# A change to a kernel

A Trainium2 kernel in raw Bass. Each change is traced through the code before it is run; then its result is given, and at the end why.

## The inputs

From the reference program:

~~~python
D_MODEL = 1024
BATCH = 1
SEQ = 512
DEPTH = 1
CHUNK = 64
Q_BLOCK = 128
DA_HEADS = 4
DA_HEAD_DIM = 64
DA_WIDTH = DA_HEADS * 2 * DA_HEAD_DIM
SB_HEADS = 8
SB_HEAD_DIM = 64
SB_WIDTH = SB_HEADS * SB_HEAD_DIM
MIX_WIDTH = DA_WIDTH + SB_WIDTH
IN_WIDTH = 3 * DA_WIDTH + 3 * SB_WIDTH
REL_BUCKETS = 32
REL_MAX_DIST = 128
N_GROUPS = 4
EXPERTS_PER_GROUP = 8
N_EXPERTS = N_GROUPS * EXPERTS_PER_GROUP
TOP_K = 2
EXPERT_HIDDEN = 512
MOE_BLOCK = 256
EPS = 1e-6
CTX_LEN = 256
GRID_W = 64
FOURIER_GROUPS = 4
FOURIER_GROUP_DIM = 128
FOURIER_WIDTH = FOURIER_GROUPS * FOURIER_GROUP_DIM
MLA_HEADS = 8
QK_NOPE_DIM = 64
QK_ROPE_DIM = 32
V_HEAD_DIM = 64
Q_LORA_RANK = 256
KV_LORA_RANK = 128
MIX_WIDTH_2 = FOURIER_WIDTH + MLA_HEADS * V_HEAD_DIM
KV_COL = FOURIER_WIDTH + Q_LORA_RANK
IN_WIDTH_2 = FOURIER_WIDTH + Q_LORA_RANK + KV_LORA_RANK + QK_ROPE_DIM
D_FF = -(-8 * D_MODEL // (3 * 256)) * 256
ROPE_BASE = 10000.0
NORM_EPS = 1e-6
_drawn_inputs = setup_inputs
def setup_inputs(seed=0):
    out = dict(first_inputs(seed))
    for name, value in second_inputs(seed + 1).items():
        if name != "x":
            out[name + "_2"] = value
    return out
def setup_inputs(seed=0):
    import zlib
    import numpy as np
    out = dict(_drawn_inputs(seed))
    spreads = {}
    factors = {'qn_g': 2.677,
     'kn_g': 3.153,
     'lam_q1': 62.068,
     'sb_out_g': 2.824,
     'b_router_g': 53.608,
     'b_router_e': 6.544,
     'ctx_2': 3.155,
     'g_q_a_2': 8.0,
     'g_kv_a_2': 2.978,
     'lam_k2': 2.77,
     'subln_g': 4.071,
     'g_ffn': 2.86,
     'b_ada_2': 3.83,
     'g_post_mix_2': 4.877,
     'g_pre_ffn_2': 3.261,
     'g_post_ffn_2': 4.54}
    for name, (base, spread) in spreads.items():
        noise = np.random.default_rng([zlib.crc32(name.encode()), seed]).standard_normal(out[name].shape)
        drawn = base * np.exp(spread * noise) if base else spread * noise
        out[name] = __import__('jax').numpy.asarray(drawn.astype(out[name].dtype))
    for name, factor in factors.items():
        out[name] = (out[name] * factor).astype(out[name].dtype)
    return out
~~~

## The kernel

This version passes the check below. Parts that the changes do not touch are left out, as marked.

~~~python
from contextlib import ExitStack
import numpy as np
import concourse.bass as bass
from concourse import mybir
F32 = mybir.dt.float32
F32R = mybir.dt.float32r
SBUF_BYTES = 229376
I32 = mybir.dt.int32
ALU = mybir.AluOpType
ACT = mybir.ActivationFunctionType
AX = mybir.AxisListType.X
EPS = 1e-6
NSLOT = 5
SLOT = 4096
CAP = 64
NE = 32
# ... lines 17 to 26 left out
class Steps:
    def __init__(self, e, sem):
        self.e, self.sem, self.n = e, sem, 0
    def __call__(self, ins):
        self.n += 1
        ins.then_inc(self.sem, 1)
        self.e.wait_ge(self.sem, self.n)
def bc(a, n):
    return a.unsqueeze(len(a.shape)).to_broadcast(list(a.shape) + [n])
# ... lines 36 to 39 left out
def mm(e, o, l, r, first, last):
    return e.matmul(o, l, r, start=first, stop=last, skip_group_check=True)
# ... lines 42 to 53 left out
def body(nc, ctx, I, out):
# ... lines 55 to 62 left out
    def sem(name):
        return ctx.enter_context(nc.semaphore(name))
    ring = sb("ring", [128, NSLOT, SLOT])
    X = sb("X", [128, 4, 1024])
    B1 = sb("B1", [128, 4096])
    B23 = sb("B23", [128, 12288])
    B2, B3 = B23[:, 0:4096], B23[:, 4096:12288]
    TO = sb("TO", [128, 4096])
    TMP = sb("TMP", [128, 4096])
    CST = sb("CST", [128, C_END])
    PRM = sb("PRM", [128, N_PARAM + 320])
    LW = sb("LW", [128, 512])
    SMI = sb("SMI", [128, 28], I32)
    MISC = sb("MISC", [128, 448])
    MORE = sb("MORE", [128, SLOT])
    ps = ctx.enter_context(nc.psum_tensor("ps", [128, 8, 512], F32))
    psf = ps[:, :, :].rearrange("p b n -> p (b n)")
    P = [ps[:, b, :] for b in range(8)]
# ... lines 81 to 84 left out
    ident = CST[:, C_ID:C_ID + 128]
    blk = CST[:, C_BLK:C_BLK + 128]
    ones = CST[:, C_ONE:C_ONE + 128]
# ... lines 88 to 106 left out
    bada = prm(48)
# ... lines 108 to 113 left out
    MOD = prm(96).rearrange("p (k r) -> p k r", r=2)
# ... lines 115 to 122 left out
    S = prm(8).rearrange("p (j t) -> p j t", j=2)
# ... lines 124 to 127 left out
    junk, JX = TMP[:, 0:1024], TMP[:, 1024:2048]
    OHB = TMP[0:32, 3072:3712]
    brs = B3[0:4, 6144:6784]
    HH, HL = (again(n, [128, 8, 512], o) for n, o in (("HH", "B23"), ("HL", "TO")))
    dq, dk, sq, sk = (B3[:, 2048 * m:2048 * m + 2048].rearrange("p (m n) -> p m n", m=4) for m in range(4))
    dv = B1[:, 0:2048].rearrange("p (t n) -> p t n", t=4)
# ... lines 134 to 139 stand in the diff
    TB = TO[:, 0:2048].rearrange("p (h n) -> p h n", h=4)
    SSQ = B2[:, 3584:4096]
    OD = TO[:, 2048:4096].rearrange("p (t n) -> p t n", t=4)
# ... lines 143 to 149 stand in the diff
    DA = [(qt, h) for qt in (3, 2, 1, 0) for h in range(4)]
    oT = B3[:, 4096:6144].rearrange("p (m n) -> p m n", m=4)
    LP = [TMP[:, 1280 * k:1280 * k + 1280] for k in range(2)]
    AE = [TMP[:, 2560:3840], ring[:, 4, 2560:3840], ring[:, 0, 0:1280]]
    LH = [again(f"LH{k}", [128, 1280], "ring", SLOT * 4 + 1280 * k) for k in range(2)]
    LL = [again(f"LL{k}", [128, 1280], "TMP", 1280 * k) for k in range(2)]
    TRI = again("TRI", [128, 256], "TMP", 3840)
# ... lines 157 to 167 left out
    LT = TMP[:, 3584:4096]
    OH = [B2[:, 512 * k:512 * k + 512].rearrange("p (t n) -> p t n", t=4) for k in range(2)]
    OHX = B2[:, 1024:1536].rearrange("p (t n) -> p t n", t=4)
    XT = [B2[:, 1536 + 1024 * k:2560 + 1024 * k].rearrange("p (c n) -> p c n", c=8) for k in range(2)]
    SL = TMP[0:64, 0:512]
    HG = [TMP[0:64, 512 + 512 * k:1024 + 512 * k] for k in range(2)]
    HT = [TMP[:, 1536 + 256 * k:1792 + 256 * k].rearrange("p (f n) -> p f n", f=4) for k in range(2)]
    YH, YL = again("YH", [128, 1024], "TMP", 2048), again("YL", [128, 1024], "TMP", 3072)
    XG = B2[:, 0:1024]
    OHT = [again(f"OHT{k}", [128, 512], "B23", 1024 + 2560 * k) for k in range(2)]
    TAB = MISC[:, 0:2 * NCOL].rearrange("p (n w) -> p n w", w=2)
    PAIR = MISC[:, 112:112 + NE].rearrange("p (n w) -> p n w", w=2)
    SRC = MISC[:, 96:112].rearrange("p (t j w) -> p t j w", t=4, j=2)
    gate = SRC[:, :, :, 1].rearrange("p t j -> p j t")
    IDX = SMI[:, 12:28]
    place_of = LW[:, 0:512]
# ... lines 184 to 189 left out
    def tmp(*shape):
        n = int(np.prod(shape))
        w = TMP[:, dat[0]:dat[0] + n]
# ... lines 193 to 203 left out
    WX = [B3[:, 0:4096], B2, ring[:, 3, :]]
    WXU = [w.rearrange("p (w c n) -> p w c n", w=2, c=4) for w in WX[0:2]]
    WX2 = WX[2].rearrange("p (h c n) -> p h c n", h=2, c=4)
    OX = [TMP[:, 256 * j:256 * j + 256].rearrange("p (t n) -> p t n", t=4) for j in range(2)]
    XX = TMP[:, 512:1024].rearrange("p (c n) -> p c n", c=8)
    SX, HX, YX = TMP[0:64, 1024:1536], TMP[0:64, 3584:4096], TMP[:, 2304:2816]
    TX = TMP[:, 2048:2304].rearrange("p (f n) -> p f n", f=4)
# ... lines 211 to 214 left out
    OGX, OGT = TMP[:, 2816:3072].rearrange("p (t n) -> p t n", t=4), TMP[:, 3072:3584]
    jc = TMP[:, 0:1024]
# ... lines 217 to 257 left out
    items, I_PROJ, I_ADA = [], [], {}
# ... lines 259 to 266 left out
        I_ADA[b] = len(items)
        items.append(I["w_ada_2"][b])
    ada_of = {i: b for b, i in I_ADA.items()}
# ... lines 270 to 303 left out
    where, before, landed = [], [], []
# ... lines 305 to 307 left out
    for i in range(len(items)):
# ... lines 309 to 312 left out
        if I_EXP + 9 <= i < iw:
            line_up.sort(key=freed.get)
        if i == LEAVE_TO:
            line_up.remove(NSLOT + 2)
        if i == I_OUT:
            line_up = [where[i1], where[iw], where[i0], 2]
        k = LAST_SLOTS.get(i, line_up[0])
# ... lines 320 to 323 left out
        before.append(max([j for j in range(i) if where[j] == k], default=None))
        where.append(k)
        count[k] += 16
        landed.append(count[k])
    last_in_TO = max(j for j in range(len(items)) if where[j] == NSLOT + 2)
    def slot_at(i, lo, hi):
        k = where[i]
        return ring[:, k, lo:hi] if k < NSLOT else (B3[:, 0:4096], B3[:, 4096:8192], TO, MORE)[k - NSLOT][:, lo:hi]
    def slot(i, n, cols, at=0):
        return slot_at(i, at, at + n * cols).rearrange("p (c n) -> p c n", c=n)
    ADA_DA = {i: 6 + i // 2 for i in range(0, 12, 2)}
    W1, W0 = slot(i1, 8, 416), slot(i0, 8, 512)
    WQ = slot(iw, 2, 768)
# ... lines 337 to 339 left out
    WO2 = [slot(I_OUT + h, 8, 512) for h in range(2)]
    slot_in = [sem(f"slot{k}_in") for k in range(NSLOT + 4)]
    x_in = [sem(f"x{t}_in") for t in range(4)]
    unit0_in = sem("unit0_in")
    prm_in, cst_in, ohb_in, brow_out, tbr_in, zero_out = (
        sem(n) for n in ("prm_in", "cst_in", "ohb_in", "brow_out", "tbr_in", "zero_out"))
    x_sq, xs_act = sem("x_sq"), sem("xs_act")
    eps_set, zero_set, x_rstd, xn_act, xn_dve, qg_set, brow_mm, brow_cp = (
        sem(n) for n in ("eps_set", "zero_set", "x_rstd", "xn_act", "xn_dve", "qg_set", "brow_mm", "brow_cp"))
    xT_mm, hT_hi, hT_lo, proj_hi, proj_lo, proj_mm = (
        sem(n) for n in ("xT_mm", "hT_hi", "hT_lo", "proj_hi", "proj_lo", "proj_mm"))
    dn_act, dn_mm, dqk_out, dv_out, sq_out, sk_out, sv_out = (
        sem(n) for n in ("dn_act", "dn_mm", "dqk_out", "dv_out", "sq_out", "sk_out", "sv_out"))
    tb_set, lam_dot, lam_exp, lam_set, cs_exp, cs_set = (
        sem(n) for n in ("tb_set", "lam_dot", "lam_exp", "lam_set", "cs_exp", "cs_set"))
    da_r, da_q = sem("da_r"), sem("da_q")
# ... lines 356 to 373 stand in the diff
    ctx_in, cr_act, cr_dve, cT_mm, cT_dve = (sem(n) for n in ("ctx_in", "cr_act", "cr_dve", "cT_mm", "cT_dve"))
    cx_mm, cx_act, cx_dve = (sem(n) for n in ("cx_mm", "cx_act", "cx_dve"))
    go_dve, go_pe, go_act, ov_dve, ov_pe, ov_act, ov_wa, ov_wb, ov_w2, ov_step, ov_done = (
        sem(n) for n in ("go_dve", "go_pe", "go_act", "ov_dve", "ov_pe", "ov_act", "ov_wa", "ov_wb", "ov_w2", "ov_step", "ov_done"))
    spent = x_in + [prm_in, cst_in, ohb_in, brow_out, tbr_in, zero_out, eps_set, x_rstd, x_sq, xs_act, xn_act, xn_dve, qg_set, brow_mm, brow_cp,
                    xT_mm, hT_hi, hT_lo, proj_hi, proj_lo, proj_mm, dn_act, dn_mm, dqk_out, dv_out, sq_out, sk_out, sv_out,
                    tb_set, lam_dot, lam_exp, lam_set, cs_exp, cs_set, da_s, da_max, da_exp, da_w, da_q, da_r, da_T, da_wt, da_o, od_out,
                    ada_mm, ada_row, ada_T, ada_mod, tri_set, sb_z, sb_log, sb_relu, sb_lsel, sb_split, sb_s, sb_exp,
                    sb_asel, sb_oT, sbn_act, sbn_mm, sbn_out, od_sq, od_rs, od_nrm, od_T, od_hi, od_lo, so_hi, so_lo, wo_hi, x1,
                    sb_o, wo_lo, wo_mm, h2_sq, h2_rs, h2_T, h2c_act, h2c_dve, lg_mm, lg_cp, lg_T]
# ... lines 384 to 399 left out
    gu_last, last_mm, gf_u = (sem(n) for n in ("gu_last", "last_mm", "gf_u"))
    ws_hi, ws_lo, gu_mm, sg_act, at_dve, as_hi, as_lo, down_mm, gf_act, gf_dve = (
# ... lines 402 to 408 stand in the diff
            return wo_lo, 4 * (j - I_WO) + 4
        if j < I_OUT and j in (i1, iw, i0):
# ... lines 411 to 438 left out
    def sync(e):
        def load(i):
            n = items[i].shape[1:]
            to = slot_at(i, 0, n[0]) if len(n) == 1 else slot_at(i, 0, 4096).rearrange("p (r n) -> p r n", r=2)
            e.dma_start(to, items[i]).then_inc(slot_in[where[i]], 16)
# ... lines 444 to 447 left out
        e.dma_start(slot_at(0, 1024, 4096), items[0][:, 1024:4096]).then_inc(slot_in[where[0]], 16)
        for i in range(1, 4):
            load(i)
        e.wait_ge(brow_cp, 2)
        e.dma_start(bdram, brs).then_inc(brow_out, 16)
# ... lines 453 to 458 stand in the diff
            e.dma_start(TB[:, h, :], bass.AP(tensor=bdram.tensor, offset=640 * h, ap=[[1, 128], [1, 512]])).then_inc(tbr_in, 16)
        e.wait_ge(sb_o, 4)
        e.wait_ge(dn_mm, 8)
        load(I_ADA[8])
        load(I_ADA[9])
        for i in range(I_ADA[10], I_EXP):
            e.wait_ge(*consumed(before[i]))
            load(i)
        load(I_EXP)
        for i in range(I_EXP + 1, I_EXP + 5):
            e.wait_ge(*consumed(before[i]))
# ... lines 470 to 474 left out
        e.wait_ge(lg_mm, 1)
        load(I_EXP + 8)
        e.wait_ge(h2n, 4)
        e.dma_start(xndram.rearrange("(t p) n -> p t n", p=128), xn).then_inc(xn_out, 16)
        for i in range(I_EXP + 9, i0):
# ... lines 480 to 487 left out
            e.wait_ge(*consumed(before[i]))
# ... lines 489 to 496 left out
        e.wait_ge(*consumed(before[i0]))
        load(i0)
        e.wait_ge(tail_mm, 16)
        e.dma_start(TMP[:, 3072:4096], I["ROPE"]).then_inc(rope_in, 16)
        e.wait_ge(*consumed(before[I_OUT]))
# ... lines 502 to 506 left out
        e.wait_ge(*consumed(before[I_OUT + 1]))
# ... lines 508 to 510 left out
        for i in range(I_OUT + 2, len(items)):
            if i == I_OUT + 3:
                e.wait_ge(fi_mm, 4)
            e.wait_ge(*consumed(before[i]))
# ... lines 515 to 518 left out
                e.dma_start(out[0, 128 * k:128 * k + 128, c], X[:, k, c]).then_inc(out_done, 16)
        e.wait_ge(out_done, 16 * 5)
    def gpsimd(e):
# ... lines 522 to 527 stand in the diff
            for g in (2, 1, 0):
                if i < 8:
                    e.wait_ge(sb_relu, 3 * i + 3 - g)
# ... lines 531 to 536 left out
        e.wait_ge(si_set, 1)
        e.wait_ge(gate_set, 2)
        for k in range(4):
# ... lines 540 to 546 stand in the diff
            e.memset(XG, 0.0).then_inc(xg_zero, 1)
            e.wait_ge(xg_zero, p - 1)
            e.indirect_dma_start(out=XG, out_offset=None, in_=xndram, in_offset=bass.IndirectOffsetOnAxis(ap=IDX[:, p:p + 1], axis=0),
# ... lines 550 to 556 left out
    def pe_pass(e):
# ... lines 558 to 560 left out
        e.wait_ge(cm_add, 4 * NE - 8)
# ... lines 562 to 565 left out
        for k in range(4):
            for d in range(2):
                m = mm(e, P[5][64 * d:64 * d + 64, 128 * k:128 * k + 128], OGX[:, k, :], ident, True, True)
# ... lines 569 to 577 left out
        for f in range(4):
            m = e.transpose(P[4][:, 64 * f:64 * f + 64], HX[:, 128 * f:128 * f + 128], ident[0:64, 0:64])
# ... lines 580 to 592 left out
    def tensor(e):
        e.wait_ge(cst_in, 16)
        for k in range(4):
            if k == 2:
                e.wait_ge(xn_act, 1)
            else:
                e.wait_ge(xn_dve, (1, 2, 0, 3)[k])
            for c in range(8):
# ... lines 601 to 620 stand in the diff
        for n in range(16):
            kind, u = n // 4, n % 4
            hi, lo = UH[n % 2][:, :], UL[n % 2][:, :]
            if kind < 2:
                hi, lo = (w.rearrange("p (c n) -> p c n", c=8) for w in (hi, lo))
                if n == 6:
                    e.wait_ge(brow_cp, 2)
                if n == 7:
                    e.wait_ge(sq_out, 4)
                e.wait_ge(proj_lo, n + 1)
# ... lines 631 to 638 stand in the diff
                    e.wait_ge(ohb_in, 16)
                    e.wait_ge(prm_in, 16)
                    mm(e, P[6][0:4, :], RB, OHB[:, 0:512], True, True)
                    mm(e, P[7][0:4, 0:128], RB, OHB[:, 512:640], True, True).then_inc(brow_mm, 1)
            else:
# ... lines 644 to 648 left out
                e.wait_ge(proj_lo, n + 1)
                for k in range(4):
                    if k == 3 and n == 8:
# ... lines 652 to 666 stand in the diff
        def below(i, o, tri, tri_r, d):
            n, k = 512 - 128 * d, i % 2
            if n >= 256:
# ... lines 670 to 680 left out
            m.then_inc(proj_mm, 1)
        def head_norm(j):
# ... lines 683 to 689 stand in the diff
        for i in range(10):
            if i == 1:
# ... lines 692 to 733 left out
            mm(e, P[6 + m // 2], blk, SSQ, True, True).then_inc(sbn_mm, 1)
        def turn_rows(n):
# ... lines 736 to 742 stand in the diff
                t = e.transpose(P[5][:, 128 * m:128 * m + 128], OD[:, qt, 128 * m:128 * m + 128], ident)
            t.then_inc(od_T, 1)
# ... lines 745 to 774 left out
        for i in range(18):
# ... lines 776 to 780 left out
            else:
# ... lines 782 to 786 left out
                for c in range(qt + 1):
                    t = e.transpose(P[4][:, 128 * c:128 * c + 128], E[(i - 2) % 3][0][:, 128 * c:128 * c + 128], ident)
# ... lines 789 to 805 left out
            if i in ADA_DA:
                ada_product(ADA_DA[i])
# ... lines 808 to 826 left out
        for c in range(8):
# ... lines 828 to 831 left out
            t.then_inc(h2_T, 1)
        for c in range(8):
            e.wait_ge((h2c_dve, h2c_act)[c % 2], c // 2 + 1)
            m = mm(e, P[0][64 * (c % 2):64 * (c % 2) + 64, :], WR[:, c, :], h2T[:, c, :], c < 2, c >= 6)
        m.then_inc(lg_mm, 1)
        e.wait_ge(lg_cp, 1)
        for k in range(4):
            t = e.transpose(P[1][:, 128 * k:128 * k + 128], LT[:, 128 * k:128 * k + 128], ident)
        t.then_inc(lg_T, 1)
        idle_products(7)
        e.wait_ge(ms_set, 1)
# ... lines 843 to 847 left out
        m.then_inc(rank_mm, 1)
        idle_products(4)
        def gather(p):
            k = p % 2
            e.wait_ge(oh_set, 3 * p + 3)
            if p == 0:
                e.wait_ge(h2n, 4)
# ... lines 855 to 861 left out
        def turn_in(p):
            e.wait_ge(xg_in, 16 * p - 16)
            e.wait_ge(ga_xt, 2 * p)
            e.wait_ge(cm_add, 8 * (p - 2) if p > 2 else 8)
# ... lines 866 to 870 left out
        def combine(p, k):
            if k == 0:
                e.wait_ge(row_set, p + 1)
                e.wait_ge(yl_set, 2 * p + 2)
            if k == 1 and p >= 1:
                e.wait_ge(cm_add, 8 * p)
                e.wait_ge(ga_xt, min(2 * p + 6, NE))
            if k >= 2:
                e.wait_ge(cm_add, 8 * p + 2 * k - 2)
# ... lines 880 to 882 left out
            m.then_inc(cm_mm, 1)
        def down_pair(p, h):
            i = item_of[2 * p, 2 + h]
            w = slot_at(i, 0, 4096).rearrange("p (r f n) -> p r f n", r=2, f=4)
            e.wait_ge(slot_in[where[i]], landed[i])
# ... lines 888 to 892 left out
        def combine_half(p, h, banks):
            e.wait_ge(row_set, p + 1)
            e.wait_ge(yl_set, 2 * p + h + 1)
            for k, b in enumerate(banks):
                if p == NE // 2 - 1 and h:
                    e.wait_ge(cm_add, 8 * p + k + 1)
# ... lines 899 to 920 left out
        for x in range(NE):
# ... lines 922 to 927 left out
            e.wait_ge(slot_in[where[i]], landed[i])
            for c in range(8):
# ... lines 930 to 933 left out
                if c == 4:
                    e.wait_ge(slot_in[where[j]], landed[j])
# ... lines 936 to 945 left out
            if 2 <= x < NE - 2 and x % 2 == 0:
                if x > 2:
                    e.wait_ge(cm_add, 8 * (x // 2 - 1))
# ... lines 949 to 957 left out
        e.wait_ge(cm_add, 8 * p)
# ... lines 959 to 968 left out
        def turn_x(k):
            b = (6, 0, 4, 6)[k]
            e.wait_ge(xo_act, (4, 8, 11, 14)[k])
            if k == 0:
                e.wait_ge(cm_add, 4 * NE)
# ... lines 974 to 981 left out
        e.wait_ge(slot_in[where[i1]], landed[i1])
        e.wait_ge(cm_add, 4 * NE - 14)
# ... lines 984 to 988 left out
        e.wait_ge(cm_add, 4 * NE - 8)
        down_pair(p, 0)
        e.wait_ge(cx_act, 1)
        mm(e, P[2][:, 256:512], ones, LW[:, 0:256], True, True).then_inc(cx_mm, 1)
# ... lines 993 to 997 left out
        e.wait_ge(slot_in[where[iw]], landed[iw])
# ... lines 999 to 1025 left out
        mm(e, P[6], ones, QSQ[1], False, True).then_inc(qn_mm, 1)
# ... lines 1027 to 1046 left out
        mm(e, P[6], ones, KSQ, True, True).then_inc(kvn_mm, 1)
# ... lines 1048 to 1135 left out
        for i in range(35):
# ... lines 1137 to 1161 left out
            if i in (32, 33):
                h = i - 32
                e.wait_ge(slot_in[where[I_OUT + h]], landed[I_OUT + h])
# ... lines 1165 to 1255 left out
    def scalar(e):
# ... lines 1257 to 1280 left out
        def proj_high(n):
# ... lines 1282 to 1287 left out
            elif u == 0 or n == 1:
                e.wait_ge(slot_in[where[I_PROJ[n // 4]]], landed[I_PROJ[n // 4]])
# ... lines 1290 to 1312 left out
        def logs(i, g):
# ... lines 1314 to 1322 left out
            e.activation(d, d, ACT.Ln, bias=1.0).then_inc(sb_log, 1)
# ... lines 1324 to 1355 left out
        def wo_high(n):
            h, u = WO[n]
            if n % 4 == 0:
                e.wait_ge(slot_in[where[I_WO + h]], landed[I_WO + h])
# ... lines 1360 to 1365 left out
        def so_norm(m):
# ... lines 1367 to 1371 left out
            ln(LW[:, 0:512], P[6 + m // 2], 64).then_inc(sbn_act, 1)
            e.wait_ge(sbn_act, 3 * m + 2)
            rsqrt(LW[:, 0:512]).then_inc(sbn_act, 1)
# ... lines 1375 to 1434 left out
        for k in range(4):
            e.wait_ge(x1, 5 + k)
            e.activation(junk, X[:, k, :], ACT.Square, accum_out=ss[:, k:k + 1]).then_inc(h2_sq, 1)
            e.wait_ge(h2_sq, k + 1)
        ln(rs, ss, 1024).then_inc(h2_rs, 1)
        e.wait_ge(h2_rs, 1)
        rsqrt(rs).then_inc(h2_rs, 1)
        for c in range(1, 8, 2):
            e.wait_ge(h2_T, c + 1)
            e.activation(h2T[:, c, :], P[c], ACT.Identity, scale=g_ffn[:, c:c + 1]).then_inc(h2c_act, 1)
        e.wait_ge(h2_rs, 2)
        for k in range(4):
            e.activation(xn[:, k, :], X[:, k, :], ACT.Identity, scale=rs[:, k:k + 1]).then_inc(h2n, 1)
# ... lines 1448 to 1451 left out
        def y_high(p, h):
            e.wait_ge((dn_half, dn_mm2)[h], p + 1)
            e.activation(YH[:, 512 * h:512 * h + 512], P[6 + h], ACT.Copy, scale=PAIR[:, p, 1:2]).then_inc(yh_set, 1)
        e.wait_ge(si_set, 1)
        for x in range(NE):
# ... lines 1457 to 1469 left out
            if x == 1:
                e.wait_ge(tbl_out, 128)
                for h in range(2):
                    e.dma_start(MISC[64 * h:64 * h + 64, 0:2 * NCOL], tdram.rearrange("(s n) w -> s (n w)", s=CAP)).then_inc(tbl_in, 16)
            if 2 <= x < NE - 2 and x % 2 == 0:
                p = x // 2 - 1
                if p:
                    e.wait_ge(cm_mm, 4 * p)
                else:
                    e.wait_ge(pair_set, 2)
                for h in range(2):
                    y_high(p, h)
        e.wait_ge(cm_mm, 2 * NE - 8)
# ... lines 1483 to 1485 left out
        def turned_rows(k):
            e.wait_ge(xo_T, 2 * k + 2)
            for c in range(4, 8):
                e.activation(hT[:, c, 128 * k:128 * k + 128], P[(7, 1, 5, 7)[k]][:, 128 * c - 512:128 * c - 384], ACT.Identity,
                             scale=Am[:, c, 0:1], bias=MOD[:, c, 0:1]).then_inc(hT_act, 1)
        def row_norm(k):
            n = (0, 4, 8, 11)[k]
            if k < 2:
                e.wait_ge(cm_add, 4 * NE - 3 + k)
# ... lines 1495 to 1503 left out
            e.activation(DR[k], ident, ACT.Identity, scale=rs[:, k:k + 1]).then_inc(xo_act, 1)
# ... lines 1505 to 1509 left out
        e.wait_ge(row_set, p + 1)
        e.activation(LW[:, 0:256], P[2][:, 0:256], ACT.Square).then_inc(cx_act, 1)
        e.wait_ge(slot_in[where[i1]], landed[i1])
# ... lines 1513 to 1517 left out
        ln(LW[:, 256:512], P[2][:, 256:512], 128).then_inc(cx_act, 1)
        e.wait_ge(cx_act, 2)
        rsqrt(LW[:, 256:512]).then_inc(cx_act, 1)
# ... lines 1521 to 1533 left out
        e.wait_ge(slot_in[where[i0]], landed[i0])
# ... lines 1535 to 1625 left out
        def ffn_high(n):
# ... lines 1627 to 1632 left out
            if n % 2 == 0:
                e.wait_ge(slot_in[where[i]], landed[i])
# ... lines 1635 to 1643 left out
        def modulated_half(s):
            r = slice(256 * s, 256 * s + 256)
            for c in range(9):
                if c in (2, 3, 6, 7):
# ... lines 1648 to 1651 left out
                    e.activation(HF[c % 4], P[b][:, 256 * (c % 2):256 * (c % 2) + 256], ACT.Identity,
                                 scale=Af[:, c:c + 1], bias=MOD[:, 24 + c:25 + c, 0]).then_inc(h3_act, 1)
# ... lines 1654 to 1707 left out
        e.activation(rs[:, 3:4], ss_b, ACT.Ln, scale=1.0 / 1024, bias=eps_b).then_inc(gf_act, 1)
        e.wait_ge(gf_act, 12)
        rsqrt(rs[:, 3:4]).then_inc(gf_act, 1)
    def v_pass(e):
        e.wait_ge(go_dve, 1)
        e.sem_clear(go_dve)
        step = Steps(e, ov_step)
        step(e.tensor_scalar(itf, itf, 1.0, None, ALU.add))
        step(e.tensor_scalar(cmpx, incl[0:1, :], itf[0:1, :], None, ALU.is_le))
        step(e.tensor_reduce(cell[:, 0:1], cmpx, AX, ALU.add))
        step(e.tensor_copy(icell, cell))
        step(e.tensor_scalar(basex, itf, -float(CAP), -float(NE * CAP), ALU.mult, ALU.add))
        for j in range(2):
            step(e.scalar_tensor_tensor(out=OX[j], in0=bc(S[:, j, :], CAP), scalar=basex, in1=mid(iota[:, 0:CAP], 4),
                                        op0=ALU.add, op1=ALU.is_equal))
        step(e.tensor_tensor(OGX, OX[0], bc(gate[:, 0, :], CAP), ALU.mult))
        step(e.tensor_tensor(OX[0], OX[0], OX[1], ALU.add))
        step(e.tensor_tensor(OX[1], OX[1], bc(gate[:, 1, :], CAP), ALU.mult))
        e.tensor_tensor(OGX, OGX, OX[1], ALU.add).then_inc(ov_dve, 1)
        e.wait_ge(ov_pe, 1)
        e.tensor_tensor(XX, P[0].rearrange("p (c n) -> p c n", c=8), bc(g_ffn, CAP), ALU.mult).then_inc(ov_dve, 1)
# ... lines 1729 to 1736 left out
    def vector(e):
# ... lines 1738 to 1750 left out
        def proj_low(n):
            w, u = slot(I_PROJ[n // 4], 8, 512), n % 4
            src = w[:, 2 * u:2 * u + 2, :] if n // 4 in (2, 3) else w[:, :, 128 * u:128 * u + 128]
            if n < 4:
                src = slot(I_PROJ[0], 8, 128, 1024 * u)
# ... lines 1756 to 1771 stand in the diff
        e.tensor_scalar(qg, qg, -0.125, None, ALU.mult).then_inc(qg_set, 1)
        for c in range(8):
            e.wait_ge(hT_hi, c + 1)
# ... lines 1775 to 1782 stand in the diff
                e.tensor_scalar(brs[:, 512:640], P[7][0:4, 0:128], -1.0, None, ALU.mult).then_inc(brow_cp, 1)
                for j in range(2):
# ... lines 1785 to 1787 left out
            if n == 1:
# ... lines 1789 to 1794 left out
                step = Steps(e, cs_set)
                step(e.tensor_scalar(ce, ce, 1.0, None, ALU.add))
                step(e.reciprocal(ce, ce))
                step(e.memset(CS, 0.0))
                e.tensor_tensor(CS[:, :, 0:2], cc, ce, ALU.mult).then_inc(cs_set, 1)
                e.tensor_copy(TRI[:, :], CST[:, C_NTRI:C_NTRI + 256]).then_inc(tri_set, 1)
            if 5 <= n <= 8:
                if n == 5:
# ... lines 1803 to 1810 stand in the diff
            e.tensor_copy(dv[:, k, :], P[DV_BANKS[k]]).then_inc(dv_out, 1)
        e.wait_ge(qg_set, 1)
# ... lines 1813 to 1834 left out
        def so_gain(m):
            e.wait_ge(sbn_act, 3 * m + 3)
            times(oT[:, m, :], oT[:, m, :], sbg, LW[:, 0:512], ALU.mult).then_inc(sbn_out, 1)
# ... lines 1838 to 1855 left out
        def wo_low(n):
# ... lines 1857 to 1859 left out
            minus(lo, slot(I_WO + h, 8, 512)[:, 2 * u:2 * u + 2, :], hi).then_inc(wo_lo, 1)
# ... lines 1861 to 1863 left out
        for i in range(17):
# ... lines 1865 to 1873 left out
            if i - 1 in ADA_DA:
                ada_rows(ADA_DA[i - 1])
# ... lines 1876 to 1887 left out
            if i - 1 in ADA_DA:
                ada_cols(ADA_DA[i - 1])
# ... lines 1890 to 1905 left out
        od_low(3)
        for n in range(2, 10):
# ... lines 1908 to 1914 stand in the diff
                step(e.tensor_scalar(Af, MOD[:, 32:40, 0], 1.0, None, ALU.add))
                step(e.tensor_tensor(Af, Af, g_pref, ALU.mult))
                step(e.tensor_tensor(GPm, MOD[:, 16:24, 0], g_post, ALU.mult))
                step(e.tensor_tensor(GPf, MOD[:, 40:48, 0], g_postf, ALU.mult))
# ... lines 1919 to 1924 left out
        for c in range(0, 8, 2):
            e.wait_ge(h2_T, c + 1)
            e.tensor_scalar(h2T[:, c, :], P[c], g_ffn[:, c:c + 1], None, ALU.mult).then_inc(h2c_dve, 1)
        e.wait_ge(lg_mm, 1)
        e.tensor_copy(LT, P[0]).then_inc(lg_cp, 1)
        step = Steps(e, rt_step)
        def tt(o, a, b, op):
            step(e.tensor_tensor(o, a, b, op))
        def red(o, a, op):
            step(e.tensor_reduce(o, a, AX, op))
        def first_max(l, n):
            top, eq, hot, ix = tmp(4), tmp(4, n), tmp(4, n), tmp(4)
            red(top, l, ALU.max)
            tt(eq, l, bc(top, n), ALU.is_equal)
            tt(eq, eq, mid(i99[:, 0:n], 4), ALU.mult)
            red(ix, eq, ALU.min)
            tt(hot, mid(i99[:, 0:n], 4), bc(ix, n), ALU.is_equal)
            return top, hot
        pl = P[1].rearrange("p (t n) -> p t n", t=4)
        e.wait_ge(h2_rs, 2)
        e.wait_ge(lg_T, 1)
        tt(L, pl[:, :, 0:36], bc(rs, 36), ALU.mult)
        tt(L2, pl[:, :, 64:100], bc(rs, 36), ALU.mult)
# ... lines 1948 to 1954 left out
        step(e.scalar_tensor_tensor(out=l8b, in0=oh1, scalar=NEG, in1=l8, op0=ALU.mult, op1=ALU.add))
        top2, oh2 = first_max(l8b, 8)
        for j, hot in enumerate((oh1, oh2)):
            tt(MM[:, j].rearrange("p t (g n) -> p t g n", g=4), hot.unsqueeze(2).to_broadcast([128, 4, 4, 8]), bc(goh, 8), ALU.mult)
        e.tensor_tensor(MS, MM[:, 0], MM[:, 1], ALU.add).then_inc(ms_set, 1)
        ej, wk, rank, S0, cnt, cond = tmp(2, 4), tmp(2, 4, 32), tmp(2, 4), tmp(2, 4), tmp(32), tmp(2, 4)
        tt(wk, MM, each(iexp), ALU.mult)
        red(ej, wk, ALU.add)
        step(e.tensor_scalar(S0, ej, float(CAP), None, ALU.mult))
        e.wait_ge(rank_mm, 1)
        tt(wk, MM, P[2][:, 0:128].rearrange("p (t n) -> p t n", t=4).unsqueeze(1).to_broadcast([128, 2, 4, 32]), ALU.mult)
        step(e.tensor_copy(cnt, P[2][:, 128:160]))
# ... lines 1967 to 1974 stand in the diff
                e.wait_ge(ga_mm, 2 * p - 2)
            if p:
                e.wait_ge(oh_set, 3 * p)
            for j, dst in ((0, OH[k]), (1, OHX)):
                e.scalar_tensor_tensor(out=dst, in0=bc((S if p else S0)[:, j, :], 128), scalar=-128.0 * p, in1=mid(iota, 4),
# ... lines 1980 to 1982 left out
        def gathered(p):
# ... lines 1984 to 1986 left out
            for n in range(2):
                e.wait_ge(ga_mm, 2 * p + n + 1)
                e.tensor_tensor(XT[k][:, 4 * n:4 * n + 4, :], P[n].rearrange("p (c n) -> p c n", c=4),
                                bc(g_ffn[:, 4 * n:4 * n + 4], 128), ALU.mult).then_inc(ga_xt, 1)
        one_hot(0)
        gathered(0)
        e.tensor_tensor(eg, lg, bc(gtop, 4), ALU.subtract).then_inc(eg_sub, 1)
# ... lines 1994 to 2002 left out
        e.tensor_copy(SRC[:, :, :, 0], bc(tok, 2)).then_inc(gate_set, 1)
# ... lines 2004 to 2007 left out
        tt(cmp, bc(cnt, 7), mid(thr, 32), ALU.is_gt)
# ... lines 2009 to 2017 left out
        tt(cm, bc(rank, 7), thh.unsqueeze(1).unsqueeze(1).to_broadcast([128, 2, 4, 7]), ALU.is_gt)
# ... lines 2019 to 2022 left out
        step(e.tensor_scalar(cond, tj, 0.5, None, ALU.is_gt))
        tt(ov, ov, cond, ALU.mult)
        tt(ov, ov, ej, ALU.add)
        tt(ov, ov, tj, ALU.subtract)
        step(e.scalar_tensor_tensor(out=S, in0=ov, scalar=float(CAP), in1=rank, op0=ALU.mult, op1=ALU.add))
        step(e.scalar_tensor_tensor(out=wide, in0=rank, scalar=float(NCOL), in1=ov, op0=ALU.mult, op1=ALU.add))
        step(e.scalar_tensor_tensor(out=wide, in0=tj, scalar=float(1 - CAP * NCOL), in1=wide, op0=ALU.mult, op1=ALU.add))
# ... lines 2030 to 2034 left out
        def added(p, k):
            e.wait_ge(cm_mm, 4 * p + k + 1)
            if p:
                e.wait_ge(cm_add, 8 * p - 6 + 2 * k)
            else:
                e.wait_ge(h2n, 4)
            for h in range(2):
                xs = X[:, k, 512 * h:512 * h + 512]
                e.tensor_tensor(xs, P[h if k % 2 else 6 + h], xs, ALU.add).then_inc(cm_add, 1)
        def rows_of(p):
            if p >= 2:
                e.wait_ge(cm_mm, 4 * p - 4)
            e.tensor_scalar(OHT[p % 2][:, :], place_of, PAIR[:, p, 0:1], None, ALU.is_equal).then_inc(row_set, 1)
        def y_low(p, h):
            r = slice(512 * h, 512 * h + 512)
            e.wait_ge(yh_set, 2 * p + h + 1)
            times(YL[:, r], P[6 + h], PAIR[:, p, 1:2], YH[:, r], ALU.subtract).then_inc(yl_set, 1)
        def added_half(p, h, banks):
            for k, b in enumerate(banks):
                e.wait_ge(tail_mm, 8 * (p % 2) + 4 * h + k + 1)
                e.wait_ge(cm_add, 8 * p - 8 + (2 * k + h if p % 2 == 0 else 4 * h + k) + 1)
                xs = X[:, k, 512 * h:512 * h + 512]
                e.tensor_tensor(xs, P[b], xs, ALU.add).then_inc(cm_add, 1)
# ... lines 2058 to 2067 left out
        def ctx_cols(c):
            e.wait_ge(cT_mm, c // 2 + 1)
            for d in range(2):
                e.tensor_scalar(hcT[:, c + d, :], P[5][:, 256 * d:256 * d + 256], Am[:, c + d, 1:2], MOD[:, c + d, 1:2],
                                ALU.mult, ALU.add).then_inc(cT_dve, 1)
        for x in range(NE):
# ... lines 2074 to 2091 left out
            if x == 2:
                e.wait_ge(tbl_in, 32)
                for h in range(2):
# ... lines 2095 to 2101 stand in the diff
                if x > 2:
                    e.wait_ge(cm_mm, 2 * x - 4)
                for h in range(2):
# ... lines 2105 to 2110 left out
        e.wait_ge(cm_mm, 4 * p)
# ... lines 2112 to 2118 left out
        def turned_rows(k):
            e.wait_ge(xo_T, 2 * k + 1)
            for c in range(4):
                e.tensor_scalar(hT[:, c, 128 * k:128 * k + 128], P[(6, 0, 4, 6)[k]][:, 128 * c:128 * c + 128], Am[:, c, 0:1], MOD[:, c, 0:1],
# ... lines 2123 to 2136 left out
        times(KVc, P[2][:, 0:256], kvg, LW[:, 256:512], ALU.mult).then_inc(cx_dve, 1)
# ... lines 2138 to 2142 left out
        for k in (2, 3):
            e.wait_ge(cm_add, 4 * NE - 3 + k)
# ... lines 2145 to 2228 left out
        def row_max(i):
            k, p = i % 3, 2 * (i % 2)
            e.wait_ge(ml_s, i + 1)
            e.tensor_reduce(mx[:, k:k + 1], psf[:, 512 * p:512 * p + 768], AX, ALU.max).then_inc(ml_max, 1)
# ... lines 2233 to 2424 left out
    arrays, I = {}, {}
# ... lines 2426 to 2432 left out
        I[n] = nc.dram_tensor(f"in_{n}", a.shape, mybir.dt.from_np(a.dtype), kind="ExternalInput").ap()
# ... lines 2434 to 2437 left out
~~~

## The check

Each version is built for the chip and then run in the instruction-level simulator with its race detector on. The run must end, and the outputs must be finite and agree with the reference within bounds. A version can fail by a data race, a semaphore race, a deadlock, NaN or inf, wrong values, a read of memory that it has not written, or a refusal by the build. The simulator fills memory that was never written with NaN and refuses most reads of bytes that still belong to an earlier tile. The race detector takes semaphore waits and drains, with what follows from them, as order. Queue order serves between TensorE's matmuls and transposes, except in the row-tile case below; on another engine it does not order a compute instruction's write after an earlier compute instruction's read, whatever the distance. It also counts as data races, when nothing orders them, two engines on one PSUM bank and 32-partition quadrant, reads included; two matmuls from different row tiles of one tiling mode into one bank and quadrant; and two Pool instructions in which different Q7 cores both read or both write the same 16 partitions, the cores being counted from each operand's start partition. A wait on an engine's compute instruction covers its earlier compute instructions. Most reads of SBUF or PSUM bytes last written under another tensor's name are refused, padding included.

## Change 1, to the kernel above

~~~diff
--- before.py
+++ after.py
@@ -134,6 +134,7 @@
     sv = B1[:, 2048:4096].rearrange("p (t n) -> p t n", t=4)
     INIT = B1[0:64, 0:2 * NCOL].rearrange("p (n w) -> p n w", w=2)
     ADA_AT = {1: 0, 4: 1, 6: 2, 9: 3, 11: 4, 13: 5}
+    SUM_AT = {6: 0, 10: 1, 14: 2}
     SK_BANKS, DV_BANKS = (4, 5, 6, 3), (4, 5, 6, 3)
     UH, UL = ([again(f"{n}{k}", [128, 1024], "ring", SLOT * 3 + 2048 * k + a) for k in range(2)] for n, a in (("UH", 0), ("UL", 1024)))
     NORM = [ring[:, 0, 1280:1792], LW[:, 0:512]]
@@ -143,7 +144,8 @@
     CS = MISC[:, 0:256].rearrange("p (k r) -> p k r", r=32)
     lj, jk = MISC[:, 256:320], MISC[:, 320:448]
     ce = small[:, 0:16].rearrange("p (k r) -> p k r", r=2)
-    AD = [TMP[:, 2048 + 512 * g:2560 + 512 * g] for g in range(2)] + [B2[:, 2048 + 512 * g:2560 + 512 * g] for g in range(2)]
+    AC = [MORE[:, 512 * v:512 * v + 512] for v in range(8)]
+    AD = [TMP[:, 2048:2560], None] + [B2[:, 2048 + 512 * g:2560 + 512 * g] for g in range(2)]
     Z0 = small[:, 32:48]
     E = [[TMP[:, 1024 * k + 512 * j:1024 * k + 512 * j + 512] for j in range(2)] for k in range(3)]
     WT = [TMP[:, 3072 + 512 * k:3584 + 512 * k] for k in range(2)]
@@ -356,18 +358,19 @@
     da_s, da_max, da_exp, da_w, da_T, da_wt, da_o, od_out = (
         sem(n) for n in ("da_s", "da_max", "da_exp", "da_w", "da_T", "da_wt", "da_o", "od_out"))
     ada_mm, ada_row, ada_T, ada_mod, mod_set = (sem(n) for n in ("ada_mm", "ada_row", "ada_T", "ada_mod", "mod_set"))
+    ac_pool, ac_dve = sem("ac_pool"), sem("ac_dve")
     tri_set, sb_z, sb_log, sb_relu, sb_lsel, sb_split, sb_s, sb_exp, sb_asel, sb_o, sb_oT = (
         sem(n) for n in ("tri_set", "sb_z", "sb_log", "sb_relu", "sb_lsel", "sb_split", "sb_s", "sb_exp", "sb_asel", "sb_o", "sb_oT"))
     sbn_act, sbn_mm, sbn_out, od_sq, od_rs, od_nrm, od_T, od_hi, od_lo, so_hi, so_lo = (
         sem(n) for n in ("sbn_act", "sbn_mm", "sbn_out", "od_sq", "od_rs", "od_nrm", "od_T", "od_hi", "od_lo", "so_hi", "so_lo"))
     wo_hi, wo_lo, wo_mm, x1 = (sem(n) for n in ("wo_hi", "wo_lo", "wo_mm", "x1"))
-    h2_sq, h2_rs, h2_T, h2c_act, h2c_dve, h2n, lg_mm, lg_cp, lg_T, rt_step, ms_set, rank_mm, s0_set = (
-        sem(n) for n in ("h2_sq", "h2_rs", "h2_T", "h2c_act", "h2c_dve", "h2n", "lg_mm", "lg_cp", "lg_T", "rt_step", "ms_set", "rank_mm", "s0_set"))
+    h2_sq, h2_rs, h2_T, h2c_act, h2c_dve, h2n, lg_mm, lg_cp, lg_T, rt_step, ms_set, rank_mm = (
+        sem(n) for n in ("h2_sq", "h2_rs", "h2_T", "h2c_act", "h2c_dve", "h2n", "lg_mm", "lg_cp", "lg_T", "rt_step", "ms_set", "rank_mm"))
     eg_sub, e2_sub, eg_exp, gate_set, si_set = (sem(n) for n in ("eg_sub", "e2_sub", "eg_exp", "gate_set", "si_set"))
     oh_set, ga_mm, ga_xt, up_mm, up_sl, up_hg, hg_T, ht_cp, dn_mm2, yh_set, yl_set = (
         sem(n) for n in ("oh_set", "ga_mm", "ga_xt", "up_mm", "up_sl", "up_hg", "hg_T", "ht_cp", "down_mm", "yh_set", "yl_set"))
-    tbl_out, tbl_in, idx_set, xn_out, xg_zero, row_set, cm_mm, cm_add = (
-        sem(n) for n in ("tbl_out", "tbl_in", "idx_set", "xn_out", "xg_zero", "row_set", "cm_mm", "cm_add"))
+    tbl_out, tbl_in, xn_out, xg_zero, row_set, cm_mm, cm_add = (
+        sem(n) for n in ("tbl_out", "tbl_in", "xn_out", "xg_zero", "row_set", "cm_mm", "cm_add"))
     xg_in, pair_set = sem("xg_in"), sem("pair_set")
     up_half, dn_half, tail_mm, xo_sq = (sem(n) for n in ("up_half", "dn_half", "tail_mm", "xo_sq"))
     cleared = sem("cleared")
@@ -402,7 +405,8 @@
         next(again_) for n in ("ws_hi", "ws_lo", "gu_mm", "sg_act", "at_dve", "as_hi", "as_lo", "ffn_down_mm", "gf_act", "gf_dve"))
     def consumed(j):
         if j in ada_of:
-            return ada_mm, ada_of[j] + 1
+            b = ada_of[j]
+            return (ac_pool, 15 * b + 15) if b < 4 else (ac_dve, 8 * b + 8) if b < 6 else (ada_mm, b - 2)
         if j < I_WO:
             return proj_lo, 4 * I_PROJ.index(j) + 4
         if j < I_EXP:
@@ -453,6 +457,8 @@
         e.wait_ge(brow_out, 16)
         for i in range(4, I_ADA[8]):
             e.wait_ge(*consumed(before[i]))
+            if ada_of.get(before[i], 6) < 4:
+                e.wait_ge(ac_dve, 8 * ada_of[before[i]] + 8)
             load(i)
         e.wait_ge(proj_mm, 24)
         for h in range(4):
@@ -522,6 +528,16 @@
         e.wait_ge(xT_mm, 8)
         e.memset(INIT[:, :, 0], NOBODY).then_inc(zero_set, 1)
         e.memset(INIT[:, :, 1], 0.0).then_inc(zero_set, 1)
+        e.wait_ge(cs_set, 4)
+        for b in range(4):
+            w, d = slot(I_ADA[b], 8, 512), AC[2 * b]
+            e.wait_ge(slot_in[where[I_ADA[b]]], landed[I_ADA[b]])
+            e.tensor_scalar(d, w[:, 0, :], CS[:, 0, 0:1], None, ALU.mult).then_inc(ac_pool, 1)
+            for c in range(1, 8):
+                e.wait_ge(ac_pool, 15 * b + 2 * c - 1)
+                e.tensor_scalar(LW[:, 0:512], w[:, c, :], CS[:, c, 0:1], None, ALU.mult).then_inc(ac_pool, 1)
+                e.wait_ge(ac_pool, 15 * b + 2 * c)
+                e.tensor_tensor(d, d, LW[:, 0:512], ALU.add).then_inc(ac_pool, 1)
         def select(d):
             return e.affine_select(out=d, in_=d, compare_op=ALU.is_gt, fill=0.0, base=0, pattern=[[1, 128]], channel_multiplier=-1)
         for i in range(9):
@@ -540,7 +556,7 @@
             for j in range(2):
                 e.indirect_dma_start(out=tdram, out_offset=bass.IndirectOffsetOnAxis(ap=SI[:, j, k:k + 1], axis=0),
                                      in_=SRC[:, k, j, :], in_offset=None).then_inc(tbl_out, 16)
-        e.wait_ge(idx_set, 1)
+        e.wait_ge(pair_set, 3)
         e.wait_ge(xn_out, 16)
         for p in range(2, NE // 2):
             e.wait_ge(ga_mm, 2 * p)
@@ -601,20 +617,31 @@
                 t = e.transpose(P[c][:, 128 * k:128 * k + 128], xn[:, k, 128 * c:128 * c + 128], ident)
                 if k == 3:
                     t.then_inc(xT_mm, 1)
+        def ada_sum(g):
+            e.wait_ge(ac_pool, (30, 60, 60)[g])
+            e.wait_ge(ac_dve, (16, 32, 48)[g])
+            if g:
+                e.wait_ge(ada_mod, g)
+            else:
+                e.wait_ge(brow_cp, 2)
+            for v in range(4 if g < 2 else 2):
+                m = mm(e, P[7][32 * v:32 * v + 32, :], ones[:, 0:32], AC[v if g != 1 else 4 + v], True, True)
+            m.then_inc(ada_mm, 1)
+        def sum_turn(g):
+            e.wait_ge(ada_row, g + 1)
+            for j in range(4):
+                t = e.transpose(P[7][:, 128 * j:128 * j + 128], AD[0][:, 128 * j:128 * j + 128], ident)
+            t.then_inc(ada_T, 1)
         def ada_product(b):
-            w, o = slot(I_ADA[b], 8, 512), P[7 if b < 6 else 5]
-            if b:
-                e.wait_ge(ada_mod, 2 * b - 1)
-            else:
-                e.wait_ge(cs_set, 4)
-                e.wait_ge(brow_cp, 2)
+            w, o = slot(I_ADA[b], 8, 512), P[5]
+            e.wait_ge(ada_mod, 2 * (b - 6) + (2 if b > 6 else 3))
             e.wait_ge(slot_in[where[I_ADA[b]]], landed[I_ADA[b]])
             for c in range(8):
                 m = mm(e, o[32 * (c % 4):32 * (c % 4) + 32, :], CS[:, c, :], w[:, c, :], c < 4, c >= 4)
             m.then_inc(ada_mm, 1)
         def ada_turn(b):
-            e.wait_ge(ada_row, b + 1)
-            o, d = P[7 if b < 6 else 5], AD[b % 2 + 2 * (b // 6)]
+            e.wait_ge(ada_row, b - 2)
+            o, d = P[5], AD[b % 2 + 2]
             for j in range(4):
                 t = e.transpose(o[:, 128 * j:128 * j + 128], d[:, 128 * j:128 * j + 128], ident)
             t.then_inc(ada_T, 1)
@@ -631,8 +658,8 @@
                 for c in range(8):
                     if n == 0:
                         e.wait_ge(hT_lo, c + 1)
-                    if c == 5 and n - 1 in ADA_AT:
-                        ada_turn(ADA_AT[n - 1])
+                    if c == 5 and n - 1 in SUM_AT:
+                        sum_turn(SUM_AT[n - 1])
                     m = three(e, P[SK_BANKS[u] if kind else n], hi[:, c, :], lo[:, c, :], HH[:, c, :], HL[:, c, :], c == 0, c == 7)
                 m.then_inc(proj_mm, 1)
                 if n == 0:
@@ -652,15 +679,15 @@
                         e.wait_ge(sk_out, 4)
                     if k == 3 and n == 12:
                         e.wait_ge(sv_out, 4)
-                    if k == 3 and n - 1 in ADA_AT:
-                        ada_turn(ADA_AT[n - 1])
+                    if k == 3 and n - 1 in SUM_AT:
+                        sum_turn(SUM_AT[n - 1])
                     for c in range(2):
                         q = slice(128 * k, 128 * k + 128)
                         m = three(e, P[k if kind == 2 else DV_BANKS[k]], HH[:, 2 * u + c, q], HL[:, 2 * u + c, q], hi[:, c, :], lo[:, c, :],
                                   u == 0 and c == 0, u == 3 and c == 1)
                 m.then_inc(proj_mm, 1)
-            if n in ADA_AT:
-                ada_product(ADA_AT[n])
+            if n in SUM_AT:
+                ada_sum(SUM_AT[n])
         def place(i, c):
             lo = 256 if c == 3 else 0
             return P[3 * (i % 2) + min(c, 2)][:, lo:lo + 512 - 128 * c]
@@ -683,7 +710,7 @@
             if j >= 3 and j % 2:
                 e.wait_ge(sb_oT, (j - 1) // 2)
             if j == 0:
-                e.wait_ge(ada_mod, 11)
+                e.wait_ge(ada_mod, 3)
             e.wait_ge(dn_act, 3 * j + 1)
             mm(e, P[7], blk, NORM[0], True, True).then_inc(dn_mm, 1)
         e.wait_ge(sv_out, 4)
@@ -736,7 +763,7 @@
             if n:
                 e.wait_ge(od_lo, n)
             else:
-                e.wait_ge(ada_mod, 23)
+                e.wait_ge(ada_mod, 14)
             e.wait_ge(od_nrm, n + 1)
             qt = 3 - n
             for m in range(4):
@@ -1756,16 +1783,43 @@
             hi, lo = (x[n % 2][:, :].rearrange("p (c n) -> p c n", c=src.shape[1]) for x in (UH, UL))
             e.wait_ge(proj_hi, n + 1)
             minus(lo, src, hi).then_inc(proj_lo, 1)
+        def ada_part(b, cs):
+            w, d, r = slot(I_ADA[b], 8, 512), AC[2 * b + 1 if b < 4 else b - 4], 1 if b < 4 else 0
+            e.wait_ge(slot_in[where[I_ADA[b]]], landed[I_ADA[b]])
+            if b == 0:
+                e.wait_ge(cs_set, 4)
+            if b == 4:
+                e.wait_ge(ada_mm, 1)
+            for c in cs:
+                if c:
+                    e.wait_ge(ac_dve, 8 * b + c)
+                    e.scalar_tensor_tensor(out=d, in0=w[:, c, :], scalar=CS[:, c, r:r + 1], in1=d, op0=ALU.mult, op1=ALU.add).then_inc(ac_dve, 1)
+                else:
+                    e.tensor_scalar(d, w[:, 0, :], CS[:, 0, r:r + 1], None, ALU.mult).then_inc(ac_dve, 1)
+        def sum_rows(g):
+            if g:
+                e.wait_ge(ada_T, g)
+            e.wait_ge(ada_mm, g + 1)
+            e.tensor_copy(AD[0], P[7]).then_inc(ada_row, 1)
+        def sum_cols(g):
+            sums = P[7].rearrange("p (j v x) -> p j v x", j=4, v=4)[:, :, :, 0]
+            bias = bada[:, 8 * g:8 * g + 8].rearrange("p (b j) -> p j b", b=2)
+            m = MOD[:, 8 * g:8 * g + 8, :].rearrange("p (b j) r -> p j b r", b=2)
+            e.wait_ge(ada_T, g + 1)
+            if g < 2:
+                e.tensor_tensor(m, sums.rearrange("p j (b r) -> p j b r", b=2), bc(bias, 2), ALU.add).then_inc(ada_mod, 1)
+            else:
+                e.tensor_tensor(m[:, :, :, 0], sums[:, :, 0:2], bias, ALU.add).then_inc(ada_mod, 1)
         def ada_rows(b):
-            if b >= 2:
-                e.wait_ge(ada_T, b - 1)
-            e.wait_ge(ada_mm, b + 1)
-            e.tensor_copy(AD[b % 2 + 2 * (b // 6)], P[7 if b < 6 else 5]).then_inc(ada_row, 1)
+            if b >= 8:
+                e.wait_ge(ada_T, b - 4)
+            e.wait_ge(ada_mm, b - 2)
+            e.tensor_copy(AD[b % 2 + 2], P[5]).then_inc(ada_row, 1)
         def ada_cols(b):
             m = MOD[:, 4 * b:4 * b + 4, :]
-            e.wait_ge(ada_T, b + 1)
-            e.tensor_reduce(m, P[7 if b < 6 else 5].rearrange("p (j g r) -> p j r g", j=4, g=4)[:, :, 0:2, :], AX, ALU.add).then_inc(ada_mod, 1)
-            e.wait_ge(ada_mod, 2 * b + 1)
+            e.wait_ge(ada_T, b - 2)
+            e.tensor_reduce(m, P[5].rearrange("p (j g r) -> p j r g", j=4, g=4)[:, :, 0:2, :], AX, ALU.add).then_inc(ada_mod, 1)
+            e.wait_ge(ada_mod, 2 * (b - 6) + 4)
             e.tensor_tensor(m, m, bada[:, 4 * b:4 * b + 4].unsqueeze(2).to_broadcast([128, 4, 2]), ALU.add).then_inc(ada_mod, 1)
         proj_low(0)
         e.wait_ge(prm_in, 16)
@@ -1775,8 +1829,10 @@
             times(HL[:, c, :], P[c], g_attn[:, c:c + 1], HH[:, c, :], ALU.subtract).then_inc(hT_lo, 1)
         for n in range(16):
             proj_low(n + 1)
-            if n - 1 in ADA_AT:
-                ada_rows(ADA_AT[n - 1])
+            if n - 1 in SUM_AT:
+                sum_rows(SUM_AT[n - 1])
+            if 2 <= n < 14:
+                ada_part(n // 2 - 1, range(4 * (n % 2), 4 * (n % 2) + 4))
             if n == 0:
                 e.wait_ge(brow_mm, 1)
                 e.tensor_scalar(brs[:, 0:512], P[6][0:4, :], -1.0, None, ALU.mult).then_inc(brow_cp, 1)
@@ -1803,8 +1859,8 @@
                     e.wait_ge(brow_out, 16)
                 e.wait_ge(proj_mm, n)
                 e.tensor_copy(sk[:, n - 5, :], P[SK_BANKS[n - 5]]).then_inc(sk_out, 1)
-            if n - 1 in ADA_AT:
-                ada_cols(ADA_AT[n - 1])
+            if n - 1 in SUM_AT:
+                sum_cols(SUM_AT[n - 1])
         e.wait_ge(zero_out, 16)
         e.wait_ge(proj_mm, 16)
         for k in range(4):
@@ -1908,7 +1964,7 @@
             if n < 8:
                 wo_low(n)
             if n == 2:
-                e.wait_ge(ada_mod, 24)
+                e.wait_ge(ada_mod, 15)
                 step = Steps(e, mod_set)
                 step(e.tensor_scalar(Am, MOD[:, 8:16, :], 1.0, None, ALU.add))
                 step(e.tensor_tensor(Am, Am, g_pre.unsqueeze(2).to_broadcast([128, 8, 2]), ALU.mult))
@@ -1967,8 +2023,7 @@
         red(rank, wk, ALU.add)
         tt(S0, S0, rank, ALU.add)
         step(e.tensor_scalar(cond, rank, CAP - 0.5, 2.0 * NE * CAP, ALU.is_gt, ALU.mult))
-        e.tensor_tensor(S0, S0, cond, ALU.add).then_inc(s0_set, 1)
-        e.wait_ge(s0_set, 1)
+        step(e.tensor_tensor(S0, S0, cond, ALU.add))
         def one_hot(p):
             k = p % 2
             if p >= 2:
@@ -2095,7 +2150,7 @@
                     r = slice(64 * h, 64 * h + 64)
                     e.tensor_copy(PAIR[r], TAB[r, h:NE:2, :]).then_inc(pair_set, 1)
                 e.wait_ge(pair_set, 2)
-                e.tensor_copy(IDX, PAIR[:, :, 0]).then_inc(idx_set, 1)
+                e.tensor_copy(IDX, PAIR[:, :, 0]).then_inc(pair_set, 1)
             if x >= 2 and x % 2 == 0:
                 rows_of(x // 2 - 1)
             if 2 <= x < NE - 2 and x % 2 == 0:
~~~

### Trace

1. Inventory, in diff order.
- `SUM_AT = {6: 0, 10: 1, 14: 2}`.
- `AC`: eight 512-column pieces of `MORE`. `AD[0]` stays in TMP; `AD[1]` becomes None.
- New semaphores `ac_pool` and `ac_dve`; `s0_set` and `idx_set` go.
- `consumed` is remapped for the ada items, and the sync loop gains an `ac_dve` wait.
- Pool gains a four-item multiply-add loop through LW.
- TensorE: `ada_sum`/`sum_turn` on P[7] replace products 0-5; `ada_product`/`ada_turn` keep P[5] only.
- `head_norm` waits `ada_mod` 3, the od turn 14, the modulation block 15.
- Vector gains `ada_part`, `sum_rows`, `sum_cols`.
- S0's last add becomes a `step`; IDX increments `pair_set`.

2. Pool counts. Per b the increments are 1 + 7·2 = 15. For b=0, c=1 waits 1 (the first product of d), writes LW, waits 2, adds (3). c=2 waits 3 before rewriting LW. c=7 waits 13, then 14, and ends at 15. b=3 starts at 45 and ends at 60. Each read of d or LW follows a wait on its writer, and each LW rewrite follows its reader. Operands are fp32 SBUF, all 128 partitions, with a [128,1] scalar from CS, so each Q7 core keeps its own 16 partitions.

3. Is CS ready? `Steps` raises `cs_set` to 3 and the final multiply to 4. Pool waits 4, and `ada_part(0)` waits 4. The ordering is complete.

4. Vector counts. `ada_part(n // 2 - 1, ...)` runs b=0 at n=2,3; b=2 at n=6,7; b=5 at n=12,13. c=0 gives 8b+1 and c=1 waits 8b+1; at the split, c=4 waits 8b+4. The end is 8b+8, so 48 for b=5. The Trainium skill's VectorE page says DRAIN does not protect a same-engine read-after-write; these waits do.

5. AC reuse. Items 4 and 5 write AC[0] and AC[1] again, which `ada_sum(0)` reads. `if b == 4: e.wait_ge(ada_mm, 1)` waits for those matmuls, and they had waited `ac_pool` 30, so Pool's write of AC[0] is ordered too. b=5 comes later in the same stream.

6. Does `MORE` hold a weight item meanwhile? The slot initialisation is left out. However, `for i in range(4, I_ADA[8])` calls `consumed(before[i])`, and a None there would fail at `j < I_WO`. So every item up to `I_ADA[8]` uses a slot of the first four items. Ring slot 3 holds UH/UL, B3 receives q/k and TO holds HL, which leaves ring 0, 1, 2, 4 as the natural four. `load(I_EXP)` has no wait of its own, as a first use of `MORE` would have. It comes after `dn_mm` 8, which TensorE reaches after `ada_sum(2)`. The AC reads are therefore finished.

7. Item release. b<4 needs both engines: `consumed` gives `ac_pool` 15b+15 and the new line adds `ac_dve` 8b+8. b=4,5 are read by Vector only. b=6 gives `ada_mm` 4: three sums plus its product. Items 8 and 9 are loaded behind `dn_mm` 8, which follows `ac_pool` 60 and `ac_dve` 48.

8. Can the streams lock? TensorE n=6 ends wanting `ac_pool` 30 and `ac_dve` 16, and Vector reaches 16 in its n=5, needing only `proj_low(6)` first. Vector n=7 waits `ada_mm` 1, copies, then waits `proj_mm` 7 and later `ada_T` 1. TensorE n=7 turns at c=5 after `ada_row` 1, raised before those waits. The middle group: `ac_dve` 32 at Vector n=9, sum at TensorE n=10, copy and turn at 11. The last: 48 at n=13, sum at 14, turn at n=15, k=3. Item 3 is wanted at Vector n=8; with four slots in turn its predecessor would be a projection finished by `proj_lo` 8, or an earlier ada item. The exact item order is left out, but no printed line makes a cycle.

9. P[7]. `ada_sum(0)` waits `brow_cp` 2; g=1,2 wait `ada_mod` 1,2, the previous `sum_cols` read. Turns wait `ada_row`, after the copy. Four matmuls use column tiles 32v with all 128 rows, so different quadrants and no row-tile clash. For g=2 only partitions 0-63 are rewritten; 64-127 hold the earlier transposes, finite and written. `head_norm(0)` waits `ada_mod` 3, the last column read. AD[0] is rewritten only after `ada_T` g.

10. Values. After the transpose, column 128j+32v holds sum v of chunk j. `"p (j v x)"` at x=0 gives [128,4,4]. For g=0, v runs over b0r0, b0r1, b1r0, b1r1, matching `(b r)`; the destination `(b j) r` and the bias `(b j)` agree. g=1 uses AC[4..7] for MOD 8:16. g=2 fills MOD 16:24 column 0 only. Is column 1 read? `GPm` takes `MOD[:, 16:24, 0]`; `Am` takes 8:16 and the context shift uses 0:8 of column 1. No printed read touches the hole. `ones` gives the partition sum.

11. Remaining ada counts. Product 6 waits 3; product 7 waits 4, b=6's reduce; product 8 waits 6. `ada_cols(11)` reduces at 14 and adds at 15, matching both constants. `ada_T` and `ada_row` are b-2; `ada_rows(8)` waits `ada_T` 4, item 6's turn of AD[2]. For b=6, AD[2] overlays HH, but `ada_mm` 4 follows all projections. AD[1] is never indexed, since `b % 2 + 2` is 2 or 3.

12. LW on Pool against its next user, NORM[1]. The printed P[7] norm matmul waits `ada_mod` 3, behind `ac_pool` 60. ScalarE's LW write is left out; if it takes the matmul's result, as `so_norm` does, it is ordered. NORM[0] lies in ring slot 0, and Vector reads its last ada item until n=13. TensorE's `proj_mm` 16 depends on `proj_lo` 16, issued after that. ScalarE's own wait is left out.

13. Tail edits. `step(...)` on S0 waits for its own increment, and later steps share the counter. `pair_set` goes 2, then 3 with IDX; Pool waits 3, and ScalarE's wait for 2 still covers both PAIR copies. Semaphore total is unchanged: two added, two removed.

14. Weighing. No printed line leaves a fault. The riskiest new access is the reuse of AC[0] by Vector after Pool wrote it and TensorE read it, closed by `e.wait_ge(ada_mm, 1)` together with `ac_pool` 30. Residual risk is in the hidden slot order and ScalarE's NORM writes. The forecast is a pass.

Verdict before the run: it passes the check (chance of passing: 80 in 100).

### Result

The version passed the check. It also gave the right result on a Trainium2 chip.

## Why change 1 passed

A near version failed with a data race:

~~~text
RaceCondition: Single-core race (core 0)
READ(MISC_59) without proper synchronization with prior op WRITE(MISC_59) which is DVE instruction #33, but this READ is only synchronized with DVE instructions through #32.
Prior Instruction I-2496 : DVE TensorTensor wait:S[cs_set]>=3 out=[dt.float32@MISC_59_set:[[448, 128], [32, 8], [1, 2]]] in=[dt.float32@PRM_56_set+103:[[1247, 128], [1, 16]], dt.float32@PRM_56_set+1140:[[1247, 128], [1, 16]]] op=AluOpType.mult  update:S[cs_set]++1
[cut]
~~~

From that version to this one:

~~~diff
--- before.py
+++ after.py
@@ -1787,4 +1787,6 @@
             w, d, r = slot(I_ADA[b], 8, 512), AC[2 * b + 1 if b < 4 else b - 4], 1 if b < 4 else 0
             e.wait_ge(slot_in[where[I_ADA[b]]], landed[I_ADA[b]])
+            if b == 0:
+                e.wait_ge(cs_set, 4)
             if b == 4:
                 e.wait_ge(ada_mm, 1)
~~~

The closest break is the first read of `CS` on VectorE. In the `n == 1` block, `Steps` raises `cs_set` to 1, 2 and 3, waiting on each. The last write, `e.tensor_tensor(CS[:, :, 0:2], cc, ce, ALU.mult).then_inc(cs_set, 1)`, raises it to 4 with no wait behind it. At n = 2 `ada_part(0, ...)` reads `CS[:, 0, 1:2]` on the same engine. The line that orders them is `if b == 0: e.wait_ge(cs_set, 4)`.

The near version differs only by that line. Its message names the write as a DVE TensorTensor waiting `cs_set` at 3 and incrementing it, DVE instruction #33, while the READ is synchronized only through #32. The reader is cut; likely it is the `tensor_scalar` for c = 0. Pool's own `e.wait_ge(cs_set, 4)` does not order VectorE's read at n = 2.

The rule comes from the message and the stated check: queue position does not make a VectorE read follow an earlier VectorE write. The VectorE skill page agrees that DRAIN gives no such safety, but it also reports that one intervening DVE op removed the stale read. Here the `TRI` copy stands between the two, so harm on a chip is unproven (near version on chip: not run).

The other reuse, `AC[0]` at b = 4, rests on `e.wait_ge(ada_mm, 1)`, which follows `ac_pool` 30.

The trace in hindsight. The forecast was right. Step 3 decided it: `cs_set` reaches 4 at the final multiply, and both Pool and `ada_part(0)` wait for 4, exactly what the near version lacked on VectorE. Step 14 nevertheless ranked the `AC[0]` reuse as riskiest.

Step 8 is false in "needing only `proj_low(6)` first": `ada_part(1, ...)` also waits for `landed[I_ADA[1]]` and for its own `ac_dve` values. Its counts 16, 32 and 48 recount correctly.

Steps 6 and 8 guessed the slot order, and step 12 rested on ScalarE's left-out norm writes. The pass settles for the checker the doubts about `MORE`, the load cycle and `LW`. The correct chip run supports the result without proving every ordering.

To carry over. When a change adds a VectorE reader of a small table built through `Steps`, check whether the table's last write increments without a wait, and whether the new reader waits for that final count even on the same engine.
